# A change to a kernel

A Trainium2 kernel in raw Bass. Each change is traced through the code before it is run; then its result is given, and at the end why.

## The inputs

From the reference program:

~~~python
D_MODEL = 1024
BATCH = 1
SEQ = 1024
DEPTH = 1
DEC_BATCH = 8
DEC_SEQ = 4
PAST_LEN = 1024
PAGE_SIZE = 128
N_HEADS = 8
HEAD_DIM = 64
KV_HEADS = 4
ATT_WIDTH = N_HEADS * HEAD_DIM
IDX_HEADS = 8
IDX_DIM = 64
TOPK_MAX = 256
Q_BLOCK = 128
HG_HEADS = 4
HG_KDIM = 128
HG_VDIM = 128
HG_KWIDTH = HG_HEADS * HG_KDIM
HG_VWIDTH = HG_HEADS * HG_VDIM
HG_CHUNK = 64
D_FF = 2816
ROPE_THETA = 10000.0
NORM_EPS = 1e-6
_SEGMENTS = (ATT_WIDTH, KV_HEADS * HEAD_DIM, KV_HEADS * HEAD_DIM,
             IDX_HEADS * IDX_DIM, IDX_DIM, IDX_HEADS,
             HG_KWIDTH, HG_KWIDTH, HG_VWIDTH, HG_VWIDTH,
             D_MODEL, D_MODEL)
IN_COLS = sum(_SEGMENTS)
kernel_name = 'hybrid_dsa_hgrn2_macaron_step'
F32 = jnp.float32
~~~

The reference program's inputs, by name, type and shape:

~~~text
x_prompt: float32 [1, 1024, 1024]
x_sample: float32 [8, 4, 1024]
cache_k: float32 [1, 80, 128, 4, 64]
cache_v: float32 [1, 80, 128, 4, 64]
cache_idx_k: float32 [1, 80, 128, 64]
state_hgrn: float32 [1, 8, 4, 128, 128]
page_table: int32 [8, 8]
hg_lower_bound: float32 [2, 512]
ffn1_norm: float32 [1, 1024]
ffn1_w_gate: float32 [1, 1024, 2816]
ffn1_w_up: float32 [1, 1024, 2816]
ffn1_w_down: float32 [1, 2816, 1024]
mix_norm: float32 [1, 1024]
w_in: float32 [1, 1024, 5704]
q_norm: float32 [1, 64]
k_norm: float32 [1, 64]
hg_norm: float32 [1, 128]
w_branch_attn: float32 [1, 512, 1024]
w_branch_hgrn: float32 [1, 512, 1024]
w_out: float32 [1, 1024, 1024]
ffn2_norm: float32 [1, 1024]
ffn2_w_gate: float32 [1, 1024, 2816]
ffn2_w_up: float32 [1, 1024, 2816]
ffn2_w_down: float32 [1, 2816, 1024]
~~~

## The kernel

This version passes the check below. Parts that the changes do not touch are left out, as marked.

~~~python
import math
from contextlib import ExitStack
import numpy as np
import concourse.bass as bass
from concourse import mybir
from concourse.bass import DynSlice
F32 = mybir.dt.float32
F32R = mybir.dt.float32r
I32 = mybir.dt.int32
ACT = mybir.ActivationFunctionType
ALU = mybir.AluOpType
AX = mybir.AxisListType
P = 128
D = 1024
KD = D // P
SEQ = 1024
TILES = SEQ // P
TT = TILES + 1
DB, DT = 8, 4
NS = DB * DT
T = SEQ + NS
CH = 352
NCH = T // CH
TP = 1152
CHW = 384
CHUNK = [(0, 384), (384, 384), (768, 288)]
# ... lines 27 to 29 left out
EPS = 1e-6
UNIT = 1024
class Scope:
    retired = []
    def __init__(self, nc, tag):
        self.nc, self.tag, self.stack, self.sems, self.cleared = nc, tag, ExitStack(), [], []
        self.blocks = ExitStack()
# ... lines 37 to 41 left out
        for sem in self.cleared:
# ... lines 43 to 46 left out
    def sb(self, name, shape, dt=F32, side=None, align=32):
        return self.stack.enter_context(self.nc.sbuf_tensor(f"{self.tag}_{name}", shape, dt, side=side, align_bytes=align))
    def ps(self, name, shape, dt=F32):
        return self.stack.enter_context(self.nc.psum_tensor(f"{self.tag}_{name}", shape, dt))
    def sem(self, name):
        self.sems.append(self.nc.alloc_semaphore(name=f"{self.tag}_{name}"))
        return self.sems[-1]
# ... lines 54 to 56 left out
        for sem in Scope.retired:
            pool.sem_clear(sem)
        self.cleared = list(Scope.retired)
def split_product(nc, out, w_hi, w_lo, x_hi, x_lo, first, last):
    nc.tensor.matmul(out, w_hi, x_hi, start=first, stop=False)
    nc.tensor.matmul(out, w_hi, x_lo, start=False, stop=False)
    return nc.tensor.matmul(out, w_lo, x_hi, start=False, stop=last)
def idle_products(nc, out, ident, count):
    for _ in range(count):
        nc.tensor.matmul(out, ident[:, :], ident[:, :], start=True, stop=True)
RAW = 3
# ... lines 68 to 107 stand in the diff
        if x_in is not None:
            row_loaded = [s.sem(f"row_loaded{n}") for n in range(3)]
# ... lines 110 to 115 left out
        if y_out is not None:
            row_stored = [s.sem(f"row_stored{n}") for n in range(2)]
# ... lines 118 to 125 stand in the diff
        def size(c):
            return CHUNK[c][1]
        def width(n):
            return P if n < TILES else NS
        def tokens(n):
# ... lines 131 to 136 stand in the diff
            return OUTS_PER * LAST + KD * (c + 1)
        @block.sync
        def _(sp):
            def load(i, u, wait=True):
# ... lines 141 to 147 stand in the diff
                    dst = raw[:, u % RAW, :]
                sp.dma_start(dst, src).then_inc(raw_loaded[u % RAW], 16)
            if x_in is not None:
                xp = x_in[0][0].rearrange("(n p) d -> n p d", p=P)
                xs = x_in[1].rearrange("b t d -> (b t) d")
# ... lines 153 to 169 left out
                if next_gain is not None:
                    sp.dma_start(g[:, :], next_gain).then_inc(gain_in, 16)
# ... lines 172 to 181 stand in the diff
                    load(i, u)
            if x_out is not None:
                for c in range(NCH):
                    sp.wait_ge(down_added, added_through(c))
                    sp.dma_start(x_out[:, :, cols(c)], xT[:, :, cols(c)]).then_inc(x_stored, 16)
# ... lines 187 to 197 left out
        def _(pool):
            s.clear_retired(pool)
            def lo(i, u):
                pool.wait_ge(w_hi_done, 6 * i + u + 1)
                nc.gpsimd.tensor_tensor(wlo[:, u, :], raw[:, u % RAW, :], whi[:, u, :], ALU.subtract).then_inc(w_lo_done, 1)
# ... lines 203 to 214 left out
            if next_gain is not None:
                pool.wait_ge(w_lo_done, 6 * PAIRS)
                for e in range(NCH):
                    acc = total_sq[:, 0:size(e)]
# ... lines 219 to 228 left out
        def _(act):
# ... lines 230 to 241 left out
            def keep_x_low(n):
                act.wait_ge(x_turned, 2 * n + 1)
                nc.scalar.activation(xT[:, 0:HALF, tokens(n)], dn[:, 0, :].rearrange("p (a b) -> p a b", b=P)[:, :, 0:width(n)],
                                     ACT.Copy).then_inc(x_low_kept, 1)
            def keep_y_hi(n):
                for h in range(2):
                    act.wait_ge(y_turned, 2 * n + h + 1)
                    nc.scalar.activation(hhi[:, h * HALF:(h + 1) * HALF, tokens(n)], dn[:, 2 + h, :].rearrange(
                        "p (a b) -> p a b", b=P)[:, :, 0:width(n)], ACT.Copy).then_inc(y_hi_kept, 1)
# ... lines 251 to 274 stand in the diff
                if e >= NCH:
                    act.wait_ge(gu_done, QS * LAST + 2 * c + 2)
                for h in which:
                    act.wait_ge(scaled, 2 * (e - E0) + h + 1)
                    k = slice(h * HALF, (h + 1) * HALF)
                    nc.scalar.activation(hhi[:, k, cols(c)], full[:, k, 0:size(c)], ACT.Copy).then_inc(h_hi_done, 1)
            def hi(i, u):
                if u < 4:
                    if not isinstance(i, int) or i:
# ... lines 284 to 297 stand in the diff
                    row_inverse_root(n)
                    if n:
# ... lines 300 to 311 left out
                for q in range(2):
# ... lines 313 to 319 left out
                        keep_y_hi(n)
                    if q == 1:
# ... lines 322 to 337 stand in the diff
                h_hi(2)
                silu(0, 1)
# ... lines 340 to 384 left out
        def _(dve):
# ... lines 386 to 390 left out
            def newton(r, v, t):
                done(nc.vector.tensor_tensor(t, r, r, ALU.mult))
                done(nc.vector.tensor_tensor(t, t, v, ALU.mult))
                done(nc.vector.tensor_scalar(t, t, -0.5, 1.5, ALU.mult, ALU.add))
                done(nc.vector.tensor_tensor(r, r, t, ALU.mult))
# ... lines 396 to 415 left out
            def keep_y_lo(n):
                for h in range(2):
                    k = slice(h * HALF, (h + 1) * HALF)
                    dve.wait_ge(y_hi_kept, 2 * n + h + 1)
                    nc.vector.tensor_tensor(hlo[:, k, tokens(n)], dn[:, 2 + h, :].rearrange("p (a b) -> p a b", b=P)[
                        :, :, 0:width(n)], hhi[:, k, tokens(n)], ALU.subtract).then_inc(y_lo_kept, 1)
            def lo(u):
                dve.wait_ge(w_hi_done, u + 1)
# ... lines 424 to 450 stand in the diff
                c = e % NCH
                k = slice(h * HALF, (h + 1) * HALF)
                dve.wait_ge(h_hi_done, 2 * (e - E0) + h + 1)
                nc.vector.tensor_tensor(hlo[:, k, cols(c)], full[:, k, 0:size(c)], hhi[:, k, cols(c)], ALU.subtract
# ... lines 455 to 480 left out
            if x_in is not None:
# ... lines 482 to 496 left out
                for q in range(2):
                    product(0, q)
                    for n in range(5 + 2 * q, 7 + 2 * q):
                        row_in(n)
# ... lines 501 to 520 stand in the diff
            for q in range(2, QS):
# ... lines 522 to 580 left out
        def _(pe):
# ... lines 582 to 613 left out
            def sums(e):
                w = size(e % NCH)
                if e >= NCH:
                    pe.wait_ge(gathered, (KD - 1) * (e - E0 + 1))
                    if e > E0:
# ... lines 619 to 631 stand in the diff
                    pe.wait_ge(w_lo_done, 6 * i + 2 * b + 2)
# ... lines 633 to 672 left out
            if x_in is not None:
# ... lines 674 to 679 left out
                turn_y(2)
# ... lines 681 to 689 stand in the diff
                gate_up(0, q)
            for j in range(OUTS_PER):
                down(0, j)
            with pe.Fori(1, LAST) as i:
# ... lines 694 to 727 left out
CW = 256
SROW = P - NS
CHUNKS = [("ki", 1536, 0), ("q", 0, 0), ("v", 768, 0), ("q", 256, 2), ("hv", 2632, 0), ("k", 512, 0), ("hv", 2888, CW),
# ... lines 731 to 736 left out
WS = 4
# ... lines 738 to 743 left out
def token_projections(nc, hhi, hlo, w_in, q_gain, k_gain, cos, sin, ident, qT_d, kT_d, qiT_d, kiT_d, wi_d, hv_d,
# ... lines 745 to 748 left out
    with Scope(nc, "tok") as s:
        raw = s.sb("raw", [P, 2, KD, CW])
        whi = s.sb("whi", [P, WS, KD, CW], F32R)
        wlo = s.sb("wlo", [P, WS, KD, CW], F32R)
        taken = s.sb("taken", [P, 4, CW])
        sq = s.sb("sq", [P, 2, CW])
        var = s.sb("var", [P, 4])
        inv = s.sb("inv", [P, 4])
        root = s.sb("root", [P, 4])
        tmp = s.sb("tmp", [P, 4])
# ... lines 759 to 768 left out
        w_loaded = [s.sem(f"w_loaded{n}") for n in range(2)]
        tables_in, table_in = s.sem("tables_in"), s.sem("table_in")
        w_hi_done, w_lo_done = s.sem("w_hi_done"), s.sem("w_lo_done")
        proj_done, take_done, sq_done = s.sem("proj_done"), s.sem("take_done"), s.sem("sq_done")
        inv_done, root_done = s.sem("inv_done"), s.sem("root_done")
        step, out_done = s.sem("step"), s.sem("out_done")
# ... lines 775 to 797 left out
            def load(c):
                if c >= 2:
                    sp.wait_ge(w_lo_done, c - 1)
                w, at = width(c), CHUNKS[c][1]
                sp.dma_start(raw[:, c % 2, :, 0:w], wv[:, :, at:at + w]).then_inc(w_loaded[c % 2], 16)
# ... lines 803 to 891 left out
            def hi(c):
                w = width(c)
                act.wait_ge(w_loaded[c % 2], 16 * (c // 2) + 16)
                if c >= WS:
                    act.wait_ge(proj_done, STEPS.index((c - WS, TT - 1)) + 1)
                nc.scalar.activation(whi[:, c % WS, :, 0:w], raw[:, c % 2, :, 0:w], ACT.Copy).then_inc(w_hi_done, 1)
# ... lines 898 to 995 left out
SLABS = TILES - 2 + 1
# ... lines 997 to 1223 left out
SECTIONS = [("silu", 1608, 2, 0), ("silu", 3144, 2, 4), ("forget", 2120, 2, 8), ("gate", 3656, 8, 16)]
# ... lines 1225 to 1227 left out
        raw = s.sb("raw", [P, 2, UNIT], align=512)
        whi = s.sb("whi", [P, 2, UNIT], F32R)
        wlo = s.sb("wlo", [P, 2, UNIT], F32R)
# ... lines 1231 to 1238 left out
        gain = s.sb("gain", [P, SLABS], I32)
# ... lines 1240 to 1243 left out
        w_loaded = [s.sem(f"w_loaded{n}") for n in range(2)]
        w_hi_done, w_lo_done = s.sem("w_hi_done"), s.sem("w_lo_done")
# ... lines 1246 to 1253 left out
        def sections(engine, body, peel_last=False):
# ... lines 1255 to 1283 left out
            def body(n, i, pair, first):
                for u in range(2):
                    pool.wait_ge(w_hi_done, 2 * pair + u + 1)
                    nc.gpsimd.tensor_tensor(wlo[:, u, :], raw[:, u, :], whi[:, u, :], ALU.subtract).then_inc(w_lo_done, 1)
# ... lines 1288 to 1290 left out
            def body(n, i, pair, first):
                for u in range(2):
                    pe.wait_ge(w_lo_done, 2 * pair + u + 1)
                    for c in range(NCH):
                        cols, w_c = slice(CHUNK[c][0], CHUNK[c][0] + CHUNK[c][1]), CHUNK[c][1]
                        if not first:
                            pe.wait_ge(proj_read, 6 * pair + 3 * u + c - 5)
                        for k in range(KD):
                            w = slice(k * P, (k + 1) * P)
                            last = split_product(nc, proj[:, u, c, 0:w_c], whi[:, u, w], wlo[:, u, w], hhi[:, k, cols],
                                                 hlo[:, k, cols], k == 0, k == KD - 1)
                        last.then_inc(proj_done, 1)
# ... lines 1303 to 1305 left out
            def hi(u, pair):
                act.wait_ge(w_loaded[u], 16 * pair + 16)
                nc.scalar.activation(whi[:, u, :], raw[:, u, :], ACT.Copy).then_inc(w_hi_done, 1)
# ... lines 1309 to 1382 left out
def attention(nc, mixed_d, masks, pages, first_pages_in, table, qT_d, kT_d, v_prompt, v_sample, cache_k, cache_v, causal, own,
# ... lines 1384 to 1387 left out
    with Scope(nc, "att") as s:
# ... lines 1389 to 1419 left out
        loaded = {n: s.sem(f"{n}_in") for n in names}
# ... lines 1421 to 1431 left out
        mixed, share_done, heads_done, out_turned, out_kept = (s.sem("mixed"), s.sem("share_done"), s.sem("heads_done"),
                                                               s.sem("out_turned"), s.sem("out_kept"))
# ... lines 1434 to 1443 left out
        SCALE = HD ** -0.5
        out_ps = big[:, 4 * 512:5 * 512]
# ... lines 1446 to 1810 left out
UW = SEQ // 2 + NS
def recurrence(nc, mixed_d, feat_d, hv_d, state_in, state_prompt, state_sample, bound, hg_gain, resets, level_masks,
               ident, ones, xT, x_d, x_in, w_raw, load_first):
    RING = 4
    HALF_AT = (0, 4 * HD)
    with Scope(nc, "hg") as s:
# ... lines 1817 to 1834 left out
        S = s.sb("S", [P, 2, P])
# ... lines 1836 to 1839 left out
        sq = s.sb("sq", [P, UW])
        var = s.sb("var", [P, UW])
        root = s.sb("root", [P, UW])
# ... lines 1843 to 1851 left out
        gain = s.sb("gain", [P, 2])
        pairs = s.ps("pairs", [P, RING, 512])
# ... lines 1854 to 1857 left out
        tmp = sq
# ... lines 1859 to 1862 left out
        st_loaded, bound_in, reset_in, masks_in, gain_in, own_in = (s.sem("st_loaded"), s.sem("bound_in"), s.sem("reset_in"),
                                                                     s.sem("masks_in"), s.sem("gain_in"), s.sem("own_in"))
# ... lines 1865 to 1877 left out
        squared, summed, var_ready, logged, rooted, multiplied, factor_ready, root_ready, normed, rec_ready = (
            s.sem("squared"), s.sem("summed"), s.sem("var_ready"), s.sem("logged"), s.sem("rooted"), s.sem("multiplied"),
            s.sem("factor_ready"), s.sem("root_ready"), s.sem("normed"), s.sem("rec_ready"))
# ... lines 1881 to 1933 left out
        ENDS = ((slice(SEQ // 2, SEQ), slice(0, SEQ // 2)), (slice(SEQ, T), slice(SEQ // 2, WIDTH[1])))
# ... lines 1935 to 2021 left out
            def newton(h, u):
                V, w = 2 * h + u, WIDTH[u]
                pool.wait_ge(rooted, V + 1)
                nc.gpsimd.tensor_tensor(tmp[:, 0:w], root[:, 0:w], root[:, 0:w], ALU.mult).then_inc(multiplied, 1)
                pool.wait_ge(multiplied, 2 * V + 1)
                nc.gpsimd.tensor_tensor(tmp[:, 0:w], tmp[:, 0:w], var[:, 0:w], ALU.mult).then_inc(multiplied, 1)
            def refine(h, u):
                V, w = 2 * h + u, WIDTH[u]
                pool.wait_ge(factor_ready, V + 1)
                nc.gpsimd.tensor_tensor(root[:, 0:w], root[:, 0:w], tmp[:, 0:w], ALU.mult).then_inc(root_ready, 1)
# ... lines 2032 to 2104 left out
            def square(h, u):
                V, w = 2 * h + u, WIDTH[u]
                act.wait_ge(o_kept, chunks_through(h, u))
                wait(act, root_ready, V)
                nc.scalar.activation(sq[:, 0:w], oT[:, COLS[u]], ACT.Square, scale=float(P) ** -0.5).then_inc(squared, 1)
# ... lines 2110 to 2114 left out
            def inverse_root(h, u):
                V, w = 2 * h + u, WIDTH[u]
                act.wait_ge(var_ready, V + 1)
                wait(act, normed, V)
                nc.scalar.activation(root[:, 0:w], var[:, 0:w], ACT.Ln).then_inc(logged, 1)
                act.wait_ge(logged, V + 1)
                nc.scalar.activation(root[:, 0:w], root[:, 0:w], ACT.Exp, scale=-0.5).then_inc(rooted, 1)
# ... lines 2122 to 2299 left out
            def variance(h, u):
                V, w = 2 * h + u, WIDTH[u]
                dve.wait_ge(summed, V + 1)
                wait(dve, multiplied, 2 * V)
                if u == 0:
                    v, total = var[:, 0:w], sum_ps[:, 0, 0:w]
                else:
                    v, total = var[:, 0:w].rearrange("p (c t) -> p c t", c=2), sum_ps[:, :, 0:w // 2]
                nc.vector.tensor_scalar(v, total, 1.0 / P, EPS, ALU.mult, ALU.add).then_inc(var_ready, 1)
# ... lines 2309 to 2498 left out
def load_branch_weights(engine, w_attn, w_hgrn, raw, w_loaded, n, u):
    wa = w_attn.rearrange("(G g r d) n -> g d G r n", G=2, g=2, r=2)
    wr = w_hgrn.rearrange("(k p) n -> p k n", p=P)
    halves = raw[:, u, :].rearrange("p (m k f) -> p m k f", m=2, k=4)
    for g in range(2):
        for G in range(2):
# ... lines 2505 to 2522 stand in the diff
        gates_in = [s.sem(f"gates_in{n}") for n in range(2)]
        b_hi_done, b_lo_done = s.sem("b_hi_done"), s.sem("b_lo_done")
        w_hi_done, w_lo_done = s.sem("w_hi_done"), s.sem("w_lo_done")
        mult_done = s.sem("mult_done")
# ... lines 2527 to 2532 stand in the diff
            return x[:, 2 * j:2 * j + 2, c * CH:(c + 1) * CH]
        wo = w_out.rearrange("(k p) n -> p k n", p=P)
        def pairs(engine, body):
            body(0, 0, 0, True)
            with engine.Fori(1, 4) as i:
                body(0, i, i, False)
            with engine.Fori(0, 4) as i:
                body(1, i, i + 4, False)
        @block.sync
        def _(sp):
            def load_part(n):
                c, j = parts[n]
                if n >= RING:
                    sp.wait_ge(b_lo_done, n - RING + 1)
                sp.dma_start(branch[:, n % RING, :, :], part_of(mixed_d.rearrange("b p t -> p b t"), c, j)
                             ).then_inc(branch_in[n % RING], 16)
            def load_gates(i, y, first=False):
                u, c = y // 3, y % 3
# ... lines 2551 to 2557 stand in the diff
            for n in range(8):
# ... lines 2559 to 2564 left out
                load_gates(0, y)
# ... lines 2566 to 2571 stand in the diff
            def body(kind, i, pair, first):
                for u in range(2):
                    if first:
                        continue
                    pool.wait_ge(w_lo_done, 2 * pair + u - 1)
# ... lines 2577 to 2589 stand in the diff
                if n in (0, 5):
                    act.wait_ge(w_loaded[n // 5], 80)
                    hi(n // 5)
            with act.Fori(1, 4) as i:
                for u in range(2):
                    act.wait_ge(w_loaded[u], 80 * i + 80)
                    act.wait_ge(ps_done, 6 * i + 3 * u - 3)
                    hi(u)
            for u in range(2):
# ... lines 2599 to 2609 stand in the diff
                dve.wait_ge(w_hi_done, 2 * pair + u + 1)
                nc.vector.tensor_tensor(wlo[:, u, :], raw[:, u, :], whi[:, u, :], ALU.subtract).then_inc(w_lo_done, 1)
            def gate(i, u, c, first):
                y = 3 * u + c
                e = 6 * i + y
# ... lines 2615 to 2624 stand in the diff
                lo_ = mlo[:, DynSlice(2 * i + u, 1), c * CH:(c + 1) * CH].rearrange("p a t -> p (a t)")
                nc.vector.tensor_copy(hi, both[:, y % 2, :]).then_inc(m_hi_done, 1)
                dve.wait_ge(m_hi_done, e + 1)
                nc.vector.tensor_tensor(lo_, both[:, y % 2, :], hi, ALU.subtract).then_inc(m_lo_done, 1)
            def add(i, u, c):
                y = 3 * u + c
# ... lines 2631 to 2636 stand in the diff
            for n, (c, j) in enumerate(parts):
                dve.wait_ge(b_hi_done, n + 1)
                nc.vector.tensor_tensor(part_of(blo, c, j), branch[:, n % RING, :, :], part_of(bhi, c, j), ALU.subtract
# ... lines 2640 to 2655 left out
            lo(0, 4)
# ... lines 2657 to 2670 stand in the diff
                for u in range(2):
                    pe.wait_ge(w_lo_done, 2 * pair + u + 1)
                    for c in range(NCH):
                        y = 3 * u + c
                        cols = slice(c * CH, (c + 1) * CH)
# ... lines 2676 to 2686 left out
                        else:
# ... lines 2688 to 2691 left out
                            for k in range(KD):
                                w = slice(k * P, (k + 1) * P)
                                last = split_product(nc, out_ps[:, y % 3, 0:CH], whi[:, u, w], wlo[:, u, w],
                                                     mhi[:, k, cols], mlo[:, k, cols], k == 0, k == KD - 1)
                            last.then_inc(out_done, 1)
            idle_products(nc, out_ps[:, 3, 0:P], ident, 14)
            body(0, 0, 0, True)
# ... lines 2699 to 2706 stand in the diff
def build(nc, a, o):
    scratch = {name: nc.dram_tensor(f"scratch_{name}", shape, F32).ap()
               for name, shape in (("qT", (4, P, T)), ("kT", (2, P, T)), ("qiT", (4, P, T)), ("kiT", (1, P, T)),
                                   ("wi", (T, HEADS)), ("hv", (T, HG * P)), ("feat", (FEATS, P, T)), ("mixed", (8, P, T)),
                                   ("x", (P, KD, T)))}
    rows = {n: o[n].rearrange("a b t h d -> (a b t) (h d)") for n in ("k_prompt", "v_prompt", "k_sample", "v_sample")}
# ... lines 2713 to 2715 left out
    with Scope(nc, "core") as s:
        ident = s.sb("ident", [P, P])
        ones = s.sb("ones", [P, P])
        table = s.sb("table", [1, DB * PAGES], I32)
        w_loaded, x_in = [s.sem(f"w_loaded{u}") for u in range(2)], s.sem("x_in")
        values_in = [s.sem(f"values_in{n}") for n in range(SLOTS)]
        idx_pages_in, first_pages_in = s.sem("idx_pages_in"), s.sem("first_pages_in")
        with Scope(nc, "front") as front:
            hhi = front.sb("hhi", [P, KD, TP], F32R, side="right", align=512)
            hlo = front.sb("hlo", [P, KD, TP], F32R, side="right", align=512)
            with Scope(nc, "x1") as x1:
                xT = x1.sb("xT", [P, KD, T], align=512)
                feed_forward(nc, "ff1", xT, hhi, hlo, None, a["ffn1_w_gate"], a["ffn1_w_up"], a["ffn1_w_down"], ident, ones,
                             x_in=(a["x_prompt"], a["x_sample"]), gain_row=a["ffn1_norm"][0], next_gain=a["mix_norm"],
                             constants=a["t_ident"], x_out=scratch["x"])
# ... lines 2731 to 2749 left out
        with Scope(nc, "rear") as rear:
            xT = rear.sb("xT", [P, KD, T], align=512)
            with Scope(nc, "join") as join:
                w_raw = join.sb("w_raw", [P, 2, UNIT], side="right")
                w_attn, w_hgrn = a["w_branch_attn"][0], a["w_branch_hgrn"][0]
                def load_first(engine):
                    for u in range(2):
                        load_branch_weights(engine, w_attn, w_hgrn, w_raw, w_loaded, u, u)
                recurrence(nc, scratch["mixed"], scratch["feat"], scratch["hv"],
                           a["state_hgrn"][0].rearrange("b h k v -> h k b v"),
# ... lines 2760 to 2770 stand in the diff
            for sem in Scope.retired:
                pool.sem_clear(sem)
GAINS = ('mix_norm', 'ffn2_norm')
# ... lines 2774 to 2820 left out
~~~

## The check

Each version is built for the chip and then run in the instruction-level simulator with its race detector on. The run must end, and the outputs must be finite and agree with the reference within bounds. A version can fail by a data race, a semaphore race, a deadlock, NaN or inf, wrong values, a read of memory that it has not written, or a refusal by the build. The simulator fills memory that was never written with NaN and refuses most reads of bytes that still belong to an earlier tile.

## Change 1, to the kernel above

~~~diff
--- before.py
+++ after.py
@@ -68,40 +68,64 @@
 QS = 2 * NCH
 OUTS_PER = NCH * KD
 LOGS = "natural_log_exp_and_others"
+class EndRoom:
+    def __init__(self, scope):
+        self.square_sums = scope.sb("square_sums", [P, T])
+        self.root = self.square_sums[:, 0:CHW]
+        self.branches = scope.sb("branches", [P, 16 * T], F32R, align=512)
+        self.gain = scope.sb("end_gain", [P, KD])
+        weights = self.branches[:, 0:12 * UNIT].rearrange("p (a b) -> p a b", b=UNIT)
+        self.whi, self.wlo = weights[:, 0:6, :], weights[:, 6:12, :]
+        a = self.branches[:, 12 * UNIT:12 * UNIT + 4 * TP].rearrange("p (a b) -> p a b", b=TP)
+        self.ahi, self.alo = a[:, 0:2, :], a[:, 2:4, :]
+        self.loaded, self.gain_in = scope.sem("end_loaded"), scope.sem("end_gain_in")
+        self.w_hi_done, self.w_lo_done = scope.sem("end_hi_done"), scope.sem("end_lo_done")
+def gate_or_up(w_gate, w_up, n, u):
+    return (w_gate, w_up)[u % 2][0].rearrange("(k p) f -> p k f", p=P)[:, :, DynSlice((2 * n + u // 2) * P, P)]
 def feed_forward(nc, tag, xT, hhi, hlo, gain, w_gate, w_up, w_down, ident, ones, x_in=None, gain_row=None, next_gain=None,
-                 y_out=None, constants=None, x_out=None):
+                 y_out=None, constants=None, x_out=None, given=None):
     HALF = KD // 2
     LAST = PAIRS - 1
     E0 = NCH if x_in is not None else 0
+    S0 = NCH if x_in is not None else 1
     with Scope(nc, tag) as s:
         raw = s.sb("raw", [P, RAW, UNIT])
-        whi = s.sb("whi", [P, 6, UNIT], F32R)
-        wlo = s.sb("wlo", [P, 6, UNIT], F32R)
-        ahi = s.sb("ahi", [P, 2, TP], F32R)
-        alo = s.sb("alo", [P, 2, TP], F32R)
+        if given:
+            whi, wlo, ahi, alo, g = given.whi, given.wlo, given.ahi, given.alo, given.gain
+        else:
+            whi = s.sb("whi", [P, 6, UNIT], F32R)
+            wlo = s.sb("wlo", [P, 6, UNIT], F32R)
+            ahi = s.sb("ahi", [P, 2, TP], F32R)
+            alo = s.sb("alo", [P, 2, TP], F32R)
+            g = s.sb("gain", [P, KD])
         act_out = s.sb("silu", [P, 2, CHW])
         prod = s.sb("prod", [P, CHW])
-        room = s.sb("room", [P, 12 * CHW])
-        g = s.sb("gain", [P, KD])
+        room = s.sb("room", [P, (KD + 1 if given else 12) * CHW])
         small = s.sb("small", [P, 4, TT])
         gu = s.ps("gu", [P, 2, 2, 512])
         dn = s.ps("dn", [P, 4, 512])
-        rows = [room[:, n * D:(n + 1) * D] for n in range(3)]
-        gain_rows = room[:, 3 * D:4 * D]
-        junk = room[:, 4 * D:4 * D + D // 2].bitcast(mybir.dt.bfloat16)
-        sq = room[:, 0:2 * CHW].rearrange("p (a b) -> p a b", a=2)
-        full = room[:, 2 * CHW:10 * CHW].rearrange("p (a b) -> p a b", a=KD)
-        var = room[:, 10 * CHW:11 * CHW]
-        root = room[:, 11 * CHW:12 * CHW]
+        if x_in is not None:
+            rows = [room[:, n * D:(n + 1) * D] for n in range(3)]
+            gain_rows = room[:, 3 * D:4 * D]
+            junk = room[:, 4 * D:4 * D + D // 2].bitcast(mybir.dt.bfloat16)
+            sq = room[:, 0:2 * CHW].rearrange("p (a b) -> p a b", a=2)
+            full = room[:, 2 * CHW:10 * CHW].rearrange("p (a b) -> p a b", a=KD)
+            root = room[:, 11 * CHW:12 * CHW]
+        else:
+            full = room[:, 0:KD * CHW].rearrange("p (a b) -> p a b", a=KD)
+            root = room[:, KD * CHW:(KD + 1) * CHW]
         rows_out = [room[:, n * D:(n + 1) * D] for n in range(2)]
         total_sq = raw[:, 0, 0:CHW]
         sumsq, row_var, row_root, row_tmp = (small[:, n, :] for n in range(4))
-        gain_in = s.sem("gain_in")
+        gain_in = given.gain_in if given else s.sem("gain_in")
         squared, summed, var_ready, gathered = s.sem("squared"), s.sem("summed"), s.sem("var_ready"), s.sem("gathered")
         logged, rooted, step, scaled = s.sem("logged"), s.sem("rooted"), s.sem("step"), s.sem("scaled")
         h_hi_done, h_lo_done = s.sem("h_hi_done"), s.sem("h_lo_done")
         raw_loaded = [s.sem(f"raw_loaded{n}") for n in range(RAW)]
-        w_hi_done, w_lo_done = s.sem("w_hi_done"), s.sem("w_lo_done")
+        if given:
+            w_hi_done, w_lo_done = given.w_hi_done, given.w_lo_done
+        else:
+            w_hi_done, w_lo_done = s.sem("w_hi_done"), s.sem("w_lo_done")
         gu_done, silu_done, prod_done = s.sem("gu_done"), s.sem("silu_done"), s.sem("prod_done")
         a_hi_done, a_lo_done = s.sem("a_hi_done"), s.sem("a_lo_done")
         down_done, down_added = s.sem("down_done"), s.sem("down_added")
@@ -118,8 +142,6 @@
             low_turned, high_turned = s.sem("low_turned"), s.sem("high_turned")
             low_kept, high_kept = s.sem("low_kept"), s.sem("high_kept")
         block = s.block()
-        wg = w_gate[0].rearrange("(k p) f -> p k f", p=P)
-        wu = w_up[0].rearrange("(k p) f -> p k f", p=P)
         wd = w_down[0].rearrange("(j p) n -> j p n", p=P)
         def cols(c):
             return slice(CHUNK[c][0], CHUNK[c][0] + CHUNK[c][1])
@@ -131,6 +153,8 @@
             return slice(n * P, n * P + width(n))
         def tiles_within(c):
             return (CHUNK[c][0] + CHUNK[c][1]) // P if c < NCH - 1 else TT
+        def var(e):
+            return given.square_sums[:, cols(e)] if e < NCH else room[:, 10 * CHW:10 * CHW + size(e % NCH)]
         def bank(i, j):
             return j % 3 if next_gain is not None and isinstance(i, int) and i == LAST else j % 4
         def added_through(c):
@@ -141,7 +165,7 @@
                 if wait:
                     sp.wait_ge(w_lo_done, 6 * i + u - RAW + 1)
                 if u < 4:
-                    src = (wg, wu)[u % 2][:, :, DynSlice((2 * i + u // 2) * P, P)]
+                    src = gate_or_up(w_gate, w_up, i, u)
                     dst = raw[:, u % RAW, :].rearrange("p (k f) -> p k f", k=KD)
                 else:
                     src = wd[DynSlice(2 * i + u - 4, 1)].rearrange("a p n -> (a p) n")
@@ -172,10 +196,7 @@
                 load(0, 4)
                 load(0, 5)
             else:
-                sp.dma_start(g[:, :], gain).then_inc(gain_in, 16)
-                for u in range(RAW):
-                    load(0, u, False)
-                for u in range(RAW, 6):
+                for u in range(4, 6):
                     load(0, u)
             with sp.Fori(1, PAIRS) as i:
                 for u in range(6):
@@ -251,24 +272,19 @@
             def square(e, which=range(KD)):
                 c = e % NCH
                 for k in which:
-                    if e >= NCH:
-                        act.wait_ge(down_added, added_through(c) - KD + k + 1)
-                    if e < NCH:
-                        if KD * e + k >= 2:
-                            act.wait_ge(summed, KD * e + k - 1)
-                    else:
-                        if k >= 2:
-                            act.wait_ge(gathered, (KD - 1) * (e - E0) + max(k - 2, 1))
-                        elif e > E0:
-                            act.wait_ge(gathered, (KD - 1) * (e - E0))
+                    act.wait_ge(down_added, added_through(c) - KD + k + 1)
+                    if k >= 2:
+                        act.wait_ge(gathered, (KD - 1) * (e - E0) + max(k - 2, 1))
+                    elif e > E0:
+                        act.wait_ge(gathered, (KD - 1) * (e - E0))
                     nc.scalar.activation(sq[:, k % 2, 0:size(c)], xT[:, k, cols(c)], ACT.Square).then_inc(squared, 1)
             def inverse_root(e):
                 w = size(e % NCH)
-                act.wait_ge(var_ready, e - E0 + 1)
-                if e > E0:
+                act.wait_ge(var_ready, e - S0 + 1)
+                if e > S0:
                     act.wait_ge(scaled, 2 * (e - E0))
-                nc.scalar.activation(root[:, 0:w], var[:, 0:w], ACT.Ln).then_inc(logged, 1)
-                act.wait_ge(logged, e - E0 + 1)
+                nc.scalar.activation(root[:, 0:w], var(e), ACT.Ln).then_inc(logged, 1)
+                act.wait_ge(logged, e - S0 + 1)
                 nc.scalar.activation(root[:, 0:w], root[:, 0:w], ACT.Exp, scale=-0.5).then_inc(rooted, 1)
             def h_hi(e, which=(0, 1)):
                 c = e % NCH
@@ -284,14 +300,14 @@
                         act.wait_ge(gu_done, QS * i)
                 elif not isinstance(i, int) or i:
                     act.wait_ge(down_done, OUTS_PER * i)
-                act.wait_ge(raw_loaded[u % RAW], 32 * i + 16 * (u // RAW) + 16)
+                act.wait_ge(raw_loaded[u % RAW], 32 * i + 16 * (u // RAW) + 16 - (16 * (2 if u % RAW == 0 else 1) if given else 0))
                 nc.scalar.activation(whi[:, u, :], raw[:, u % RAW, :], ACT.Copy).then_inc(w_hi_done, 1)
             def silu(i, q):
                 act.wait_ge(gu_done, QS * i + q + 1)
                 w = size(q // 2)
                 nc.scalar.activation(act_out[:, q % 2, 0:w], gu[:, q % 2, 0, 0:w], ACT.Silu).then_inc(silu_done, 1)
-            nc.scalar.preload_act_table_set(LOGS)
             if x_in is not None:
+                nc.scalar.preload_act_table_set(LOGS)
                 for n in range(3):
                     row_square(n)
                     keep_x_low(n)
@@ -322,16 +338,9 @@
                         hi(0, 4)
                         hi(0, 5)
             else:
-                square(0)
-                inverse_root(0)
-                hi(0, 0)
-                square(1)
-                hi(0, 1)
                 h_hi(0)
-                hi(0, 2)
-                hi(0, 3)
+                nc.scalar.preload_act_table_set(LOGS)
                 inverse_root(1)
-                square(2)
                 h_hi(1)
                 inverse_root(2)
                 silu(0, 0)
@@ -424,27 +433,27 @@
                 nc.vector.tensor_tensor(wlo[:, u, :], raw[:, u % RAW, :], whi[:, u, :], ALU.subtract).then_inc(w_lo_done, 1)
             def total(e):
                 w = size(e % NCH)
-                return dn[:, 2 + e % 2, 0:w] if e < NCH else dn[:, 3, 0:w]
+                return dn[:, 1 + e, 0:w] if e < NCH else dn[:, 3, 0:w]
             def variance(e):
-                dve.wait_ge(summed, KD * (e - E0 + 1) if e < NCH else e - E0 + 1)
-                if e > E0:
-                    dve.wait_ge(rooted, e - E0)
-                nc.vector.tensor_scalar(var[:, 0:size(e % NCH)], total(e), 1.0 / D, EPS, ALU.mult, ALU.add
+                dve.wait_ge(summed, e - S0 + 1)
+                if e > max(S0, NCH):
+                    dve.wait_ge(rooted, e - S0)
+                nc.vector.tensor_scalar(var(e), total(e), 1.0 / D, EPS, ALU.mult, ALU.add
                                         ).then_inc(var_ready, 1)
             def refine(e):
                 w = size(e % NCH)
-                dve.wait_ge(rooted, e - E0 + 1)
+                dve.wait_ge(rooted, e - S0 + 1)
                 if e == NCH - 1:
                     dve.wait_ge(a_lo_done, 1)
                 elif e >= NCH:
                     dve.wait_ge(a_lo_done, QS * LAST + (5 if e == NCH else QS))
-                newton(root[:, 0:w], var[:, 0:w], prod[:, 0:w])
+                newton(root[:, 0:w], var(e), prod[:, 0:w])
             def scale(e, k):
                 c = e % NCH
                 if e > E0 and k % HALF == 0:
                     dve.wait_ge(h_lo_done, 2 * (e - E0) + k // HALF - 1)
                 m = nc.vector.scalar_tensor_tensor(full[:, k, 0:size(c)], xT[:, k, cols(c)], g[:, k:k + 1],
-                                                   root[:, 0:size(c)], ALU.mult, ALU.mult)
+                                                   given.root if e < S0 and given else root[:, 0:size(c)], ALU.mult, ALU.mult)
                 if k % HALF == HALF - 1:
                     m.then_inc(scaled, 1)
             def h_lo(e, h):
@@ -501,20 +510,14 @@
                     for n in range(5 + 2 * q, 7 + 2 * q):
                         keep_y_lo(n)
             else:
-                variance(0)
-                lo(0)
                 dve.wait_ge(gain_in, 16)
-                refine(0)
                 for k in range(KD):
                     scale(0, k)
-                lo(1)
                 h_lo(0, 0)
                 h_lo(0, 1)
-                variance(1)
-                lo(2)
-                lo(3)
+                for e in range(S0, NCH):
+                    variance(e)
                 normalise(1)
-                variance(2)
                 product(0, 0)
                 normalise(2)
                 product(0, 1)
@@ -619,13 +622,8 @@
                         pe.wait_ge(var_ready, e - E0)
                     nc.tensor.matmul(dn[:, 3, 0:w], ones[:, :], total_sq[:, 0:w], start=True, stop=True).then_inc(summed, 1)
                     return
-                out = dn[:, 2 + e % 2, 0:w]
-                if e % NCH >= 2:
-                    pe.wait_ge(var_ready, e - E0 - 1)
-                for k in range(KD):
-                    pe.wait_ge(squared, KD * (e - E0) + k + 1)
-                    nc.tensor.matmul(out, ones[:, :], sq[:, k % 2, 0:w], start=(k == 0), stop=(k == KD - 1)
-                                     ).then_inc(summed, 1)
+                nc.tensor.matmul(dn[:, 1 + e, 0:w], ones[:, :], given.square_sums[:, cols(e)], start=True, stop=True
+                                 ).then_inc(summed, 1)
             def gate_up(i, q, between=None):
                 c, b = q // 2, q % 2
                 if c == 0:
@@ -681,9 +679,9 @@
                 for q in range(3):
                     gate_up(0, q, rows_between)
             else:
-                idle_products(nc, gu[:, 1, 1, 0:P], ident, 10)
-                for e in range(NCH):
+                for e in range(S0, NCH):
                     sums(e)
+                idle_products(nc, gu[:, 1, 1, 0:P], ident, 16)
                 for q in range(3):
                     gate_up(0, q)
             for q in range(3, QS):
@@ -2505,18 +2503,26 @@
             engine.dma_start(halves[g * HD:(g + 1) * HD, 0, 2 * G:2 * G + 2, :], wa[g][:, G, :, DynSlice(n * P, P)]
                              ).then_inc(w_loaded[u], 16)
     engine.dma_start(halves[:, 1, :, :], wr[:, :, DynSlice(n * P, P)]).then_inc(w_loaded[u], 16)
-def merge(nc, xT, x_in, mixed_d, feat_d, w_attn, w_hgrn, w_out, raw, w_loaded, ident):
+def merge(nc, xT, x_in, mixed_d, feat_d, w_attn, w_hgrn, w_out, raw, w_loaded, ident, ones, end, w_gate, w_up, end_gain):
     RING = 3
     with Scope(nc, "merge") as s:
-        bhi = s.sb("bhi", [P, 8, T], F32R)
-        blo = s.sb("blo", [P, 8, T], F32R)
+        bhi = end.branches[:, 0:8 * T].rearrange("p (a b) -> p a b", b=T)
+        blo = end.branches[:, 8 * T:16 * T].rearrange("p (a b) -> p a b", b=T)
+        square_sums = end.square_sums
         mhi = s.sb("mhi", [P, KD, T], F32R)
         mlo = s.sb("mlo", [P, KD, T], F32R)
         whi = s.sb("whi", [P, 2, UNIT], F32R)
         wlo = s.sb("wlo", [P, 2, UNIT], F32R)
         branch = s.sb("branch", [P, RING, 2, CH])
-        gates = s.sb("gates", [P, 2, 2, CH])
-        both = s.sb("both", [P, 2, CH])
+        gates_room = s.sb("gates", [P, 3, CH])
+        both = square_sums[:, 0:2 * CH].rearrange("p (a b) -> p a b", a=2)
+        gates = [[gates_room[:, 0, :], gates_room[:, 1, :]], [gates_room[:, 2, :], square_sums[:, 2 * CH:3 * CH]]]
+        SQUARES = 2 * RING
+        squares = branch[:, :, :, :].rearrange("p a b c -> p (a b) c")
+        end_raw = gates_room[:, :, :].rearrange("p a b -> p (a b)")[:, 0:UNIT]
+        var = square_sums[:, 0:CHW]
+        free = branch[:, :, :, :].rearrange("p a b c -> p (a b c)")
+        root, tmp = free[:, 0:CHW], free[:, 2 * CH:2 * CH + CHW]
         ps = s.ps("ps", [P, 2, 2, 512])
         out_ps = s.ps("out_ps", [P, 4, 512])
         branch_in = [s.sem(f"branch_in{n}") for n in range(RING)]
@@ -2527,6 +2533,9 @@
         ps_done, gated, summed, m_hi_done, m_lo_done = (s.sem("ps_done"), s.sem("gated"), s.sem("summed"),
                                                         s.sem("m_hi_done"), s.sem("m_lo_done"))
         out_done, out_added = s.sem("out_done"), s.sem("out_added")
+        squared, gathered, last_gathered = s.sem("squared"), s.sem("gathered"), s.sem("last_gathered")
+        var_summed, var_ready, logged, rooted, refined = (s.sem("var_summed"), s.sem("var_ready"), s.sem("logged"),
+                                                          s.sem("rooted"), s.sem("refined"))
         block = s.block()
         parts = [(c, j) for c in range(NCH) for j in range(4)]
         def part_of(x, c, j):
@@ -2551,7 +2560,7 @@
                 if not first:
                     sp.wait_ge(gated, 12 * i + 2 * y - 2)
                 for m in range(2):
-                    sp.dma_start(gates[:, y % 2, m, :],
+                    sp.dma_start(gates[y % 2][m],
                                  feat_d[DynSlice(16 + 8 * m + 2 * i + u, 1)][:, :, c * CH:(c + 1) * CH
                                                                              ].rearrange("a p t -> (a p) t")
                                  ).then_inc(gates_in[y % 2], 16)
@@ -2566,6 +2575,13 @@
             with sp.Fori(1, 4) as i:
                 for y in range(6):
                     load_gates(i, y)
+            sp.wait_ge(ps_done, 24)
+            sp.wait_ge(gated, 48)
+            sp.dma_start(end.gain[:, :], end_gain).then_inc(end.gain_in, 16)
+            for u in range(4):
+                if u:
+                    sp.wait_ge(end.w_lo_done, u)
+                sp.dma_start(end_raw.rearrange("p (k f) -> p k f", k=KD), gate_or_up(w_gate, w_up, 0, u)).then_inc(end.loaded, 16)
         @block.gpsimd
         def _(pool):
             s.clear_retired(pool)
@@ -2577,13 +2593,45 @@
                     if kind == 0:
                         load_branch_weights(pool, w_attn, w_hgrn, raw, w_loaded, 2 * i + u, u)
                     else:
-                        pool.dma_start(raw[:, u, :].rearrange("p (k f) -> p k f", k=KD), wo[:, :, DynSlice((2 * i + u) * P, P)]
+                        pool.dma_start(raw[:, u, :].rearrange("p (k f) -> p k f", k=KD), wo[:, :, (2 * i + u) * P:(2 * i + u + 1) * P]
                                        ).then_inc(w_loaded[u], 16)
-            pairs(pool, body)
+                        if 2 * i + u >= 5:
+                            gather(2 * i + u - 4)
+            def gather(m):
+                for c in range(NCH):
+                    n = NCH * (m - 1) + c
+                    acc = square_sums[:, c * CH:(c + 1) * CH]
+                    pool.wait_ge(squared, n + NCH + 1)
+                    if n >= NCH:
+                        pool.wait_ge(gathered, n - NCH + 1)
+                    nc.gpsimd.tensor_tensor(acc, acc, squares[:, n % SQUARES, :], ALU.add).then_inc(gathered, 1)
+            body(0, 0, 0, True)
+            with pool.Fori(1, 4) as i:
+                body(0, i, i, False)
+            for i in range(4):
+                body(1, i, i + 4, False)
+            gather(4)
+            gather(5)
         @block.scalar
         def _(act):
             def hi(u):
                 nc.scalar.activation(whi[:, u, :], raw[:, u, :], ACT.Copy).then_inc(w_hi_done, 1)
+            def square(m):
+                for c in range(NCH):
+                    n = NCH * (m - 1) + c
+                    act.wait_ge(out_added, n + NCH + 1)
+                    if n >= SQUARES:
+                        act.wait_ge(gathered, n - SQUARES + 1)
+                    dst = squares[:, n % SQUARES, :] if m else square_sums[:, c * CH:(c + 1) * CH]
+                    nc.scalar.activation(dst, xT[:, m, c * CH:(c + 1) * CH], ACT.Square).then_inc(squared, 1)
+            def last_square(n):
+                act.wait_ge(out_added, 18 + n + 1)
+                act.wait_ge(gathered, 15)
+                nc.scalar.activation(squares[:, n, :], xT[:, KD - 2 + n % 2, n // 2 * CH:(n // 2 + 1) * CH], ACT.Square
+                                     ).then_inc(squared, 1)
+            def end_hi(u):
+                act.wait_ge(end.loaded, 16 * u + 16)
+                nc.scalar.activation(end.whi[:, u, :], end_raw, ACT.Copy).then_inc(end.w_hi_done, 1)
             for n, (c, j) in enumerate(parts):
                 act.wait_ge(branch_in[n % RING], 16 * (n // RING) + 16)
                 nc.scalar.activation(part_of(bhi, c, j), branch[:, n % RING, :, :], ACT.Copy).then_inc(b_hi_done, 1)
@@ -2599,11 +2647,24 @@
                 act.wait_ge(w_loaded[u], 16 + 320)
                 act.wait_ge(ps_done, 24 - 3 * (1 - u))
                 hi(u)
-            with act.Fori(1, 4) as i:
+            for i in range(1, 4):
                 for u in range(2):
                     act.wait_ge(w_loaded[u], 16 * i + 16 + 320)
                     act.wait_ge(out_done, 6 * i + 3 * u - 3)
                     hi(u)
+                    square(2 * i + u - 2)
+                    if 2 <= 2 * i + u - 1 < 6:
+                        end_hi(2 * i + u - 3)
+            square(KD - 4)
+            square(KD - 3)
+            for n in range(5):
+                last_square(n)
+            act.wait_ge(var_ready, 1)
+            act.wait_ge(last_gathered, 4)
+            nc.scalar.activation(root, var, ACT.Ln).then_inc(logged, 1)
+            act.wait_ge(logged, 1)
+            nc.scalar.activation(root, root, ACT.Exp, scale=-0.5).then_inc(rooted, 1)
+            last_square(5)
         @block.vector
         def _(dve):
             def lo(u, pair):
@@ -2615,10 +2676,10 @@
                 dve.wait_ge(ps_done, e + 1)
                 dve.wait_ge(gates_in[y % 2], 32 * (3 * i + y // 2) + 32)
                 for m in range(2):
-                    g = gates[:, y % 2, m, :]
+                    g = gates[y % 2][m]
                     nc.vector.tensor_tensor(g, g, ps[:, y % 2, m, 0:CH], ALU.mult).then_inc(mult_done, 1)
                 dve.wait_ge(mult_done, 2 * e + 2)
-                nc.vector.tensor_tensor(both[:, y % 2, :], gates[:, y % 2, 0, :], gates[:, y % 2, 1, :], ALU.add
+                nc.vector.tensor_tensor(both[:, y % 2, :], gates[y % 2][0], gates[y % 2][1], ALU.add
                                         ).then_inc(gated, 2)
                 dve.wait_ge(gated, 2 * e + 2)
                 hi = mhi[:, DynSlice(2 * i + u, 1), c * CH:(c + 1) * CH].rearrange("p a t -> p (a t)")
@@ -2631,6 +2692,21 @@
                 dve.wait_ge(out_done, 6 * i + y + 1)
                 x = xT[:, DynSlice(2 * i + u, 1), c * CH:(c + 1) * CH].rearrange("p a t -> p (a t)")
                 nc.vector.tensor_tensor(x, x, out_ps[:, y % 3, 0:CH], ALU.add).then_inc(out_added, 1)
+            def last_add(n):
+                dve.wait_ge(out_done, 18 + n + 1)
+                x = xT[:, KD - 2 + n % 2, n // 2 * CH:(n // 2 + 1) * CH]
+                nc.vector.tensor_tensor(x, x, out_ps[:, n % 3, 0:CH], ALU.add).then_inc(out_added, 1)
+            def last_gather(n):
+                acc = square_sums[:, n // 2 * CH:(n // 2 + 1) * CH]
+                dve.wait_ge(gathered, 15)
+                dve.wait_ge(squared, 18 + n + 1)
+                if n % 2:
+                    dve.wait_ge(last_gathered, n)
+                nc.vector.tensor_tensor(acc, acc, squares[:, n, :], ALU.add).then_inc(last_gathered, 1)
+            def end_lo(u):
+                dve.wait_ge(end.w_hi_done, u + 1)
+                nc.vector.tensor_tensor(end.wlo[:, u, :], end_raw, end.whi[:, u, :], ALU.subtract
+                                        ).then_inc(end.w_lo_done, 1)
             def gates_of(i, u, first=False):
                 for c in range(NCH):
                     gate(i, u, c, first)
@@ -2657,14 +2733,35 @@
             gates_of(3, 1)
             lo(1, 4)
             dve.wait_ge(x_in, 16)
-            with dve.Fori(0, 3) as i:
+            for i in range(3):
                 for u in range(2):
                     for c in range(NCH):
                         add(i, u, c)
                     lo(u, i + 5)
-            for u in range(2):
-                for c in range(NCH):
-                    add(3, u, c)
+                    if i:
+                        end_lo(2 * i + u - 2)
+            last_add(0)
+            last_add(1)
+            last_gather(0)
+            last_add(2)
+            last_gather(1)
+            last_add(3)
+            last_gather(2)
+            last_gather(3)
+            last_add(4)
+            dve.wait_ge(var_summed, 1)
+            nc.vector.tensor_scalar(var, ps[:, 0, 0, 0:CHW], 1.0 / D, EPS, ALU.mult, ALU.add).then_inc(var_ready, 1)
+            last_gather(4)
+            dve.wait_ge(rooted, 1)
+            nc.vector.tensor_tensor(tmp, root, root, ALU.mult).then_inc(refined, 1)
+            dve.wait_ge(refined, 1)
+            nc.vector.tensor_tensor(tmp, tmp, var, ALU.mult).then_inc(refined, 1)
+            dve.wait_ge(refined, 2)
+            nc.vector.tensor_scalar(tmp, tmp, -0.5, 1.5, ALU.mult, ALU.add).then_inc(refined, 1)
+            dve.wait_ge(refined, 3)
+            nc.vector.tensor_tensor(end.root, root, tmp, ALU.mult).then_inc(refined, 1)
+            last_add(5)
+            last_gather(5)
         @block.tensor
         def _(pe):
             def body(kind, i, pair, first):
@@ -2699,8 +2796,21 @@
             with pe.Fori(1, 4) as i:
                 body(0, i, i, False)
             body(1, 0, 4, True)
-            with pe.Fori(1, 4) as i:
+            with pe.Fori(1, 3) as i:
                 body(1, i, i + 4, False)
+            for n in range(6):
+                c, u = n // 2, n % 2
+                if n == 5:
+                    pe.wait_ge(last_gathered, 4)
+                    nc.tensor.matmul(ps[:, 0, 0, 0:CHW], ones[:, :], square_sums[:, 0:CHW], start=True, stop=True
+                                     ).then_inc(var_summed, 1)
+                pe.wait_ge(w_lo_done, 14 + u + 1)
+                pe.wait_ge(out_added, 18 + n - 2)
+                for k in range(KD):
+                    w = slice(k * P, (k + 1) * P)
+                    last = split_product(nc, out_ps[:, n % 3, 0:CH], whi[:, u, w], wlo[:, u, w],
+                                         mhi[:, k, c * CH:(c + 1) * CH], mlo[:, k, c * CH:(c + 1) * CH], k == 0, k == KD - 1)
+                last.then_inc(out_done, 1)
 OUTS = [("y_prompt", (1, SEQ, D)), ("y_sample", (DB, DT, D)), ("k_prompt", (1, 1, SEQ, KV, HD)), ("v_prompt", (1, 1, SEQ, KV, HD)),
         ("idx_k_prompt", (1, 1, SEQ, HD)), ("hgrn_prompt", (1, 1, HG, P, P)), ("k_sample", (1, DB, DT, KV, HD)),
         ("v_sample", (1, DB, DT, KV, HD)), ("idx_k_sample", (1, DB, DT, HD)), ("hgrn_sample", (1, DB, HG, P, P))]
@@ -2760,11 +2870,13 @@
                            o["hgrn_prompt"].rearrange("a b h k v -> (a b h) k v"),
                            o["hgrn_sample"].rearrange("a b h k v -> h k (a b) v"), a["hg_lower_bound"], a["hg_norm"],
                            a["t_resets"], a["t_levels"], ident, ones, xT, scratch["x"], x_in, w_raw, load_first)
-                merge(nc, xT, x_in, scratch["mixed"], scratch["feat"], w_attn, w_hgrn, a["w_out"][0], w_raw, w_loaded, ident)
+                end = EndRoom(rear)
+                merge(nc, xT, x_in, scratch["mixed"], scratch["feat"], w_attn, w_hgrn, a["w_out"][0], w_raw, w_loaded, ident, ones,
+                      end, a["ffn2_w_gate"], a["ffn2_w_up"], a["ffn2_norm"])
             hhi = rear.sb("hhi", [P, KD, TP], F32R, side="right", align=512)
             hlo = rear.sb("hlo", [P, KD, TP], F32R, side="right", align=512)
             feed_forward(nc, "ff2", xT, hhi, hlo, a["ffn2_norm"], a["ffn2_w_gate"], a["ffn2_w_up"], a["ffn2_w_down"], ident,
-                         ones, y_out=(o["y_prompt"], o["y_sample"]))
+                         ones, y_out=(o["y_prompt"], o["y_sample"]), given=end)
     with nc.Block() as block:
         @block.gpsimd
         def _(pool):
~~~

### Trace

1. Hunks in order.
- `EndRoom`: `square_sums` [P,T], `branches` [P,16T], a gain and four semaphores on the rear scope; views `whi`, `wlo`, `ahi`, `alo`, `root`.
- `feed_forward`: `given`, `S0`, smaller `room`, `var(e)`, shared gain and w semaphores.
- `sp`: ff2 loads only units 4 and 5 first.
- `act`: `square` and `inverse_root` rebased, `hi` threshold lowered, first squares dropped.
- `dve`: `total`, `variance`, `refine`, `scale` rebased; first section shortened.
- `pe`: `sums` is one matmul of `square_sums` per chunk.
- `merge` storage: `bhi`/`blo` in `branches`, `gates` and `both` rearranged, `squares` on `branch`.
- `merge` `sp`: end weights and gain loads. `pool`: `gather`. `act`: `square`, `last_square`, `end_hi`. `dve`: `last_add`, `last_gather`, `end_lo`, root of chunk 0. `pe`: last pair reordered, one sum matmul.
- `build`: `EndRoom(rear)` and arguments.

2. Storage of `branches`. 16T = 16896 columns; 12·1024 + 4·1152 = 12288 + 4608 = 16896, an exact fit. Does `end.whi` overwrite live `bhi`? `end_hi` waits `end.loaded`, and those loads follow `sp.wait_ge(ps_done, 24)`, after all eight branch units of three products. Matmuls complete in program order, by the Trainium skill's TensorE page, so the branch reads are over.

3. `end_raw` is the first 1024 of 1056 columns of `gates_room`. The load waits `gated` 48, and 24 gates increment by 2 each. The gate tiles have been read. Reloading waits `end.w_lo_done` u, which follows both readers of unit u-1. Closed.

4. `square(0)` writes `square_sums` over `both` and over gate [1][1]. It waits `out_added` c+1, which follows `out_done` c+1. Those products need all eight k of `mhi` and `mlo`; the PE wait for them lies in omitted lines, but the value dependency requires it. The reads of `both` precede them.

5. Ring of squares. `SQUARES` = 6, and for m ≥ 1, n = 3(m-1)+c. `gather` waits `squared` n+4, since `square(0)` contributes three and n counts from zero. `square` waits `gathered` n-5 before reusing a slot. With one call per m from 0 to 5, `squared` would reach 18 and `gathered` 15, matching `wait_ge(squared, 18 + n + 1)` and `wait_ge(gathered, 15)` in the tail.

6. Which m does `act` call? The loop is `for i in range(1, 4)`, `for u in range(2)`, `square(2 * i + u - 2)`:
- i=1: m = 0, 1.
- i=2: m = 2, 3.
- i=3: m = 4, 5.

After the loop stand `square(KD - 4)` and `square(KD - 3)`. `KD` is 8, so these are `square(4)` and `square(5)` again. Is the loop perhaps offset differently? `hi(u)` in it is for output unit 2i+u, from 2 to 7, and its wait `out_done` 6i+3u-3 is 3 at the first trip: the unit two behind. So the loop does cover 0 to 5, and m = 4 and 5 are squared twice.

7. Can the act stream reach the second calls? At i=3, u=0, `square(4)` has n = 9, 10, 11 and waits `gathered` 4, 5, 6. Pool runs `gather(2)` (n = 3..5) after load 6, and `gather(2)` needs `squared` 7..9, from `square(2)`. At u=1, `square(5)`, n = 12..14, waits `gathered` 7, 8, 9. `gather(3)` follows load 7 and needs `squared` 10..12, from `square(3)`. `out_added` 13..18 comes from units 4 and 5 in the DVE loop. `end_hi` gets 0, 1, 2, 3 from (1,1), (2,0), (2,1), (3,0), and `end_lo` the same four in order. No cycle appears, so the second calls are reached.

8. The second `square(4)`, n = 9, writes slot 9 % 6 = 3. Its waits are `out_added` 13 and `gathered` 4, both already met. The strongest earlier act wait is `gathered` 9, which covers gathers n = 0 to 8. Gather n = 9 reads slot 3 on pool after `pool.wait_ge(squared, 13)`, met by the first `square(4)`, and its completion makes `gathered` 10. Nothing makes the second write wait for 10. Act's rewrite of slot 3 and pool's read of slot 3 are therefore unordered; slots 4 and 5 are alike with n = 10 and 11. The second `square(5)` waits `gathered` up to 9, while gathers 12..14 read slots 0..2: the same conflict. The rewritten bytes are equal, so these overlaps alone need not spoil numbers.

9. The counts move too. After the second calls `squared` is 24 before any `last_square`. `last_gather(0)` waits `squared` 19 and `gathered` 15, and reads `squares[:, 0, :]`. `last_square(0)` also waits `gathered` 15, plus `out_added` 19, and writes that slot. The increment meant to order them is now 25, so the DVE read is unordered against the act write. If the read comes first it adds the old square of m = 5 in place of that of m = 6. Every `last_gather` n up to 5 waits at most 24, so all six tail gathers have lost their squared guard; n = 4 and 5 keep only indirect ones, if any.

10. Rest of the tail. PE at n=5 waits `last_gathered` 4, and n=4 needs `out_added` 20 only, so `last_add(4)` can finish. `var` covers columns 0..383, needing chunks 0 and 1: four gathers. `last_gather(4)` touches columns 704 and up. `root` lies in slots 0 and 1, `tmp` in slots 2 and 3; act waits `last_gathered` 4 before `root` is written, and `rooted` carries that to `tmp`. `end.root` overwrites `var` after `refined` 3. No cycle.

11. ff2. `hi` thresholds: i=0, u=4: 0+16+16-16 = 16, the first load of slot 1. i=1, u=0: 32+16-32 = 16, the first load of slot 0. `load(0, 4)` and `load(0, 5)` wait `w_lo_done` 2 and 3, met by the four `end_lo`. `dn` banks 2 and 3 hold totals 1 and 2, and `total(e)` agrees. The `var` views of chunks 1 and 2 do not touch `end.root`. All close.

12. Space: left-out allocations prevent a total, and `EndRoom` largely renames what `merge` and `feed_forward` held before. No refusal is visible.

13. Weighing. The duplicated `square(4)` and `square(5)` certainly run, and their slot writes conflict with pool's gathers with no ordering wait. The displaced `squared` count then unguards `last_gather`. The latter may also bring wrong values, but the unordered accesses come first and hold on every schedule. The forecast is a data race in `merge`, on the `branch` bytes used as `squares`.

Verdict before the run: it fails with a data race (chance of passing: 4 in 100).

### Result

The version failed with a data race.

~~~text
RaceCondition: Single-core race (core 0)
WRITE(merge_branch) without proper synchronization with prior op READ(merge_branch) which is Pool instruction #278, but this WRITE is only synchronized with Pool instructions through #277.
Prior Instruction I-18280 :  PL TensorTensor wait:S[merge_gathered]>=7 out=[dt.float32@rear_square_sums_set:[[1056, 128], [1, 352]]] in=[dt.float32@rear_square_sums_set:[[1056, 128], [1, 352]], dt.float32@merge_branch_set+1056:[[2112, 128], [1, 352]]] op=AluOpType.add  update:S[merge_gathered]++1
Current Instruction I-18426 : ACT Activation wait:S[merge_gathered]>=4 out=[dt.float32@merge_branch_set+1056:[[2112, 128], [1, 352]]] in=[dt.float32@rear_xT_set+4224:[[8448, 128], [1, 352]], 0, 1, 0] func=ActivationFunctionType.Square  update:S[merge_squared]++1
~~~

## Trying a fix

Steps 6 and 8 found this: the ACT write waiting `gathered` 4 is the second `square(4)` at n = 9, against Pool's gather of n = 9, waiting `gathered` 7, at +1056 (slot 3). The repair removes both trailing calls, so step 9's counts return to 18.

~~~diff
--- before.py
+++ after.py
@@ -2656,6 +2656,4 @@
                     if 2 <= 2 * i + u - 1 < 6:
                         end_hi(2 * i + u - 3)
-            square(KD - 4)
-            square(KD - 3)
             for n in range(5):
                 last_square(n)
~~~

The loop already squares m = 0 to 5, so `squared` stands at 18 and `last_square(n)` supplies exactly the 19 + n that `last_gather(n)` awaits. Pool's `gather(5)` still gets 18 and yields `gathered` 15, so no wait starves. No storage changes. What remains is a second fault hidden in the tail or in the handover to `ff2`, some of whose lines are left out; the printed counts there close, so a pass is likely. Chance of passing: 88 in 100.

The patched version passed the check.

The run confirms that without the repeated calls the check passes; the patched version was not run on a chip. The patch cures the fault and gives up nothing of the change: each square of m = 0 to 5 is still made once, inside the loop. By the printed waits, keeping the two calls and stopping the loop's `square` at m = 3 would mend it too; that version was not run. The pass tests the change's other hunks only together.

## Why change 1 failed

A write that reuses a ring slot must be ordered after every earlier read of that slot. The rule comes from the code and the message. Before the change, `branch` was refilled behind `b_lo_done`, and `ff2` reused its two square slots behind a `summed` count for the product two earlier.

The repeat restores equal bytes, but the early `squared` counts leave stale sums possible on a chip (not run), most plainly where `last_gather(5)` directly follows the `last_add(5)` that `last_square(5)` awaits: the Trainium skill's overview calls unsynchronized access to the same memory a real hazard.

The trace in hindsight. Steps 6 and 8 decided it. The second fault, in step 9, follows from the same two calls, and the patched version lacks it. Step 9's hedge about n = 4 and 5 closes: no printed wait orders those two gathers after their squares in the failing version. The pass also bears out, in the simulator, the closures of steps 2, 3, 10 and 11 and the guess about space in step 12. Step 4 rested on left-out PE waits and does not close by value dependency alone, since a product of chunk 0 needs only chunk 0 of `mhi` and `mlo` while `both[:, 0, :]` is read again for chunk 1; the printed DVE order closes it, with `gates_of(3, 1)` before the first `add`, whose `out_added` `square(0)` awaits.

To carry over. When calls that reuse ring slots are spread over a loop and a tail, list the index of every call: a repeated index keeps the first call's slot wait, which does not count the reads made since, and shifts every later count of the semaphore that the call increments.
